# A change to a kernel

A Trainium2 kernel in raw Bass for eight cores. Each change is traced through the code before it is run; then its result is given, and at the end why.

## The inputs

From the reference program:

~~~python
D_MODEL = 1024
BATCH = 1
SEQ = 512
DEPTH = 1
CHUNK = 64
EPS = 1e-6
NEG_INF = -1e30
SSD_EXPAND = 2
D_SSD = SSD_EXPAND * D_MODEL
SSD_HEAD_DIM = 64
SSD_HEADS = D_SSD // SSD_HEAD_DIM
SSD_GROUPS = 4
SSD_STATE = 128
CONV_K = 4
CONV_DIM = D_SSD + 2 * SSD_GROUPS * SSD_STATE
ATTN_HEAD_DIM = 64
ATTN_HEADS = D_MODEL // ATTN_HEAD_DIM
ATTN_KV_HEADS = 4
ROPE_DIM = ATTN_HEAD_DIM // 4
ROPE_THETA = 500000.0
IDX_HEADS = 8
IDX_DIM = 64
DSA_MAX_TOPK = 256
QBLOCK = 128
IN_SIZES = (D_SSD, CONV_DIM, SSD_HEADS,
            ATTN_HEADS * ATTN_HEAD_DIM, ATTN_KV_HEADS * ATTN_HEAD_DIM, ATTN_KV_HEADS * ATTN_HEAD_DIM,
            IDX_HEADS * IDX_DIM, IDX_DIM, IDX_HEADS,
            D_MODEL, D_MODEL)
IN_DIM = sum(IN_SIZES)
PEER_HEADS = 8
PEER_TOPK = 16
N_KEYS = 128
N_EXPERTS = N_KEYS * N_KEYS
PEER_DKEY = 128
PEER_BLOCK = 128
kernel_name = "hybrid_ssd_dsa_peer_adaln_block"
~~~

The reference program's inputs, by name, type and shape, before any split over the cores:

~~~text
x: float32 [1, 512, 1024]
c: float32 [1, 1024]
positions: int32 [1, 512]
w_ada: float32 [1, 1024, 6144]
b_ada: float32 [1, 6144]
g_norm1: float32 [1, 1024]
g_norm2: float32 [1, 1024]
w_in: float32 [1, 1024, 9320]
conv_w: float32 [1, 4, 3072]
conv_b: float32 [1, 3072]
dt_bias: float32 [1, 32]
a_log: float32 [1, 32]
d_skip: float32 [1, 32]
g_ssd: float32 [1, 2048]
q_norm_g: float32 [1, 64]
k_norm_g: float32 [1, 64]
w_ssd_br: float32 [1, 2048, 1024]
w_attn_br: float32 [1, 1024, 1024]
w_out: float32 [1, 1024, 1024]
w_peer_q: float32 [1, 1024, 1024]
peer_subkeys: float32 [1, 8, 2, 128, 64]
peer_u: float32 [1, 16384, 1024]
peer_v: float32 [1, 16384, 1024]
~~~

## The kernel

This version passes the check below. Parts that the changes do not touch are left out, as marked.

~~~python
from contextlib import ExitStack
from itertools import islice
import numpy as np
import concourse.bass as bass
from concourse import mybir
P = 128
CORES = 8
T, D = 512, 1024
OWN = T // CORES
OWN0 = T - OWN
NT, NK = T // P, D // P
EPS = 1e-6
BIG = 1e30
SSD_H, SSD_P, SSD_G, SSD_N = 32, 64, 4, 128
D_SSD = SSD_H * SSD_P
NY = D_SSD // P
GH = SSD_H // SSD_G
NX = (D_SSD + 2 * SSD_G * SSD_N) // P
CONV_K = 4
AH, KVH, DH = 16, 4, 64
HH = AH // 2
IH = 8
TOPK = 128
ROT = 8
ROPE_THETA = 500000.0
PH, PK, NKEYS = 8, 16, 128
QH = PH // 2
C_Z, C_XS, C_B, C_C, C_DT = 0, 2048, 4096, 4608, 5120
C_Q, C_K, C_QI, C_KI, C_WI, C_G = 5152, 6176, 6688, 7200, 7264, 7272
NSMALL = SSD_H + DH + IH
CW = 512
UW = 1024
RING = 8
AC = 512
THIRD = 2 * D
SLOTS = QH * PK
TWO_PI = 2 * np.pi
C1 = 6.28125
C2 = float(np.float32(int((TWO_PI - C1) * 2 ** 21) / 2 ** 21))
C3 = float(np.float32(TWO_PI - C1 - C2))
MAGIC = 12582912.0
PI_F = 3.1415925
OWN_PRODUCTS = ("z0", "z1", "gs", "ga")
ROW_TILES = (3, 8, 12)
ROW_BLOCKS = (("U", 0), ("U", 1), ("V", 0), ("U", 2), ("V", 1), ("U", 3), ("V", 2), ("V", 3))
GATHERS = [(n, PK * j + i) for n, j in ROW_BLOCKS for i in range(PK)]
GATHER_AT = {g: i for i, g in enumerate(GATHERS)}
FIRST_ROUNDS = 6
ATTN0 = 6
TP_BANK = (2, 3, 4, 5, 6, 4, 5, 6, 7)
OUT_UNITS = [(n, j) for n in range(2) for j in (0, 2, 1, 3)]
def unit_names():
    u = []
    for k in range(NK // 2):
        u += [("ada0", 4 * k + i) for i in range(4)] + [("kv", k)]
    rows = iter([("row", j) for j in range(4 * NK)])
    tiles = iter([("b", j) for j in range(4)] + [(f"xs{b}", j) for b in range(SSD_G) for j in range(4)])
    u += [("qi", j) for j in range(4)] + [next(tiles)] + [("q", j) for j in range(4)] + [next(tiles)] + [("q", j) for j in range(4, 8)]
    u += [("c", 0), ("c", 1), next(tiles), ("c", 2), ("c", 3), next(tiles), next(tiles), next(rows), next(tiles), next(rows)]
    for t in range(NY):
        own = OWN_PRODUCTS[t // 4]
        u += list(islice(tiles, 1)) + [(own, 2 * (t % 4)), (own, 2 * (t % 4) + 1)] + list(islice(rows, 2))
    u += [("br_a", j) for j in range(8)] + [("br_s", j) for j in range(16)]
    u += [("out", 4 * n + j) for n, j in OUT_UNITS] + [("pq", j) for j in range(8)]
    return u
SIDE = [("br_a", 7), ("out", OUT_UNITS[0][1]), ("out", OUT_UNITS[1][1])]
ALL_UNITS = unit_names()
KV_UNITS = [u for u in ALL_UNITS if u[0] == "kv"]
UNITS = [u for u in ALL_UNITS if u not in SIDE and u not in KV_UNITS]
UNIT_AT = {n: i for i, n in enumerate(UNITS)}
VEC_ORDER = {u: i for i, u in enumerate(u for u in UNITS if u[0] == "ada0")}
ROW_ORDER = {u: i for i, u in enumerate(u for u in UNITS if u[0] == "row")}
SPLIT = {u: i for i, u in enumerate(u for u in UNITS if u[0] == "b" or u[0].startswith("xs"))}
PE_UNITS = [u for u in ALL_UNITS if u not in SPLIT and u not in VEC_ORDER and u not in ROW_ORDER and u not in KV_UNITS]
LAST = {u[0]: u for u in PE_UNITS}
PE_ORDER = {u: i for i, u in enumerate(u for u in PE_UNITS if LAST[u[0]] != u)}
PACK = (("b_ada", 2 * NK), ("g1", NK), ("conv_w", NX * CONV_K), ("conv_b", NX), ("dt_bias", SSD_H), ("a_log", SSD_H),
        ("d_skip", SSD_H), ("q_g", DH), ("k_g", DH), ("mask_t", NT), ("pos", NT + 1), ("mask", T))
PACK_AT = [(n, sum(w for _, w in PACK[:i]), w) for i, (n, w) in enumerate(PACK)]
PACK_W = sum(w for _, w in PACK)
class Steps:
    def __init__(self, eng, sem):
        self.eng, self.sem, self.n = eng, sem, 0
    def __call__(self, ins):
        ins.then_inc(self.sem, 1)
        self.n += 1
        return ins
    def wait(self, behind=0):
        if self.n > behind:
            self.eng.wait_ge(self.sem, self.n - behind)
def build(nc, A):
    F, R, U32, I32 = mybir.dt.float32, mybir.dt.float32r, mybir.dt.uint32, mybir.dt.int32
    ALU, ACT, AX = mybir.AluOpType, mybir.ActivationFunctionType, mybir.AxisListType
    BASE = 16512
    KB = 1024
    def at(name, shape, kb, dt=F):
        return nc.alloc_sbuf_tensor_at(name, shape, dt, offset=BASE + int(kb * KB))
    cpos = [64 * KB]
    def const(name, shape, dt=F):
        n = 4 * int(np.prod(shape[1:]))
        t = nc.alloc_sbuf_tensor_at(name, shape, dt, offset=BASE + cpos[0])
        cpos[0] += (n + 31) // 32 * 32
        assert cpos[0] <= 85 * KB, name
        return t
    hTh, hTl = at("hTh", [P, NK, T], 0, R), at("hTl", [P, NK, T], 16, R)
    ring = at("ring", [P, RING, UW], 32)
    ident, ones, tri, after = const("ident", [P, P]), const("ones", [P, P]), const("tri", [P, P]), const("after", [P, P])
# ... lines 108 to 110 left out
    mod, cT = const("mod", [P, NK, 2]), const("cT", [P, NK])
# ... lines 112 to 123 left out
    wi = const("wi", [P, IH // 2])
    side0 = nc.alloc_sbuf_tensor_at("side0", [P, UW], F, offset=BASE + cpos[0])
    dt, ad, w_small = const("dt", [P, NT, SSD_H]), const("ad", [P, NT, SSD_H]), const("w_small", [P, NK, NSMALL])
    sm = const("sm", [P, 96])
    xT = at("xT", [P, NK, T], 85)
    kvw = at("kvw", [P, len(KV_UNITS), UW], 182)
    acc = at("acc", [P, 2, AC // 2], 133)
    cTz = at("cTz", [P, NK, 32], 143)
    xsq = at("xsq", [P, NK, T], 101)
    rms = at("rms", [P, 2, T], 149)
    xdec = at("xdec", [P, NT, CW], 85)
    btok = at("btok", [P, NT, SSD_G, SSD_N], 101)
    bT = at("bT", [P, SSD_G, T], 109)
    cacc, xsl = at("cacc", [P, 2, T], 93), at("xsl", [P, 2, T], 97)
    yT = at("yT", [P, NY, OWN], 125)
    rows1 = at("rows1", [P, 2, CW], 129)
    gt1, sh2 = rows1[:, 0], rows1[:, 1]
    whi = at("whi", [P, 2, UW], 117, R)
    wlo = [at("wlo0", [P, UW], 137, R), at("wlo1", [P, UW], 145, R)]
    ada = at("ada", [P, UW], 133)
    st = at("st", [P, CW], 141)
    mT = at("mT", [P, SSD_H, OWN], 149)
    kk = at("kk", [P, NT, KVH + 1, DH], 157)
    qq = at("qq", [P, HH + IH // 2, DH], 162)
    vt = at("vt", [P, NT, KVH * DH], 165)
    kT = at("kT", [P, 2, T], 169)
    kiT = at("kiT", [P, T], 175)
    qT = at("qT", [P, HH // 2, P], 173)
    qiT = at("qiT", [P, 2, P], 177)
    mb = at("mb", [P, T], 180)
    y = at("y", [P, D_SSD // 2], 182)
    z = at("z", [P, D_SSD // 2], 186)
    rr = at("rr", [P, SSD_H, OWN], 182)
    gs, ga = at("gs", [P, CW], 190), at("ga", [P, CW], 192)
    attn = at("attn", [P, HH * DH], 194)
    ctok = at("ctok", [P, CW], 192)
    cacC = at("cacC", [P, SSD_G, OWN], 190)
    adz = at("adz", [P, 2 * NT - 1, SSD_H], 143)
    cC = at("cC", [P, SSD_G, OWN], 206)
    cbm = at("cbm", [P, SSD_G, OWN], 192)
    hsq = at("hsq", [P, NT * KVH + HH, DH], 196)
    rot = at("rot", [P, 4, 32, ROT], 202)
    spl = at("spl", [P, 4, P], 141)
    rl = at("rl", [P, 4, T], 149)
    sco, work = at("sco", [P, T], 196), at("work", [P, T], 198)
    selm, eqm, cum = at("selm", [P, T], 200), at("eqm", [P, T], 202), at("cum", [P, T], 204)
    pm, pexp, pts = at("pm", [P, 2, T], 196), at("pexp", [P, 2, T], 200), at("pts", [P, 2, NT, P], 109)
    ytmp, ysq = at("ytmp", [P, CW], 204), at("ysq", [P, CW], 204)
    rows2 = at("rows2", [P, 4, CW], 157)
    sc2, gt2, g2, xh = (rows2[:, i] for i in range(4))
    attnT = at("attnT", [P, 4, P], 194)
    side = [at("side1", [P, UW], 175), side0, at("side2", [P, UW], 113)]
    mg, mgt, mgT = at("mg", [P, CW], 173), at("mgt", [P, CW], 175), at("mgT", [P, 4, P], 178)
    x1, h2h, h2T = at("x1", [P, CW], 165), at("h2h", [P, CW], 167), at("h2T", [P, 4, P], 169)
    x1sq = at("x1sq", [P, CW], 171)
    subk = at("subk", [P, PH, NKEYS], 149)
    pq, pqT = at("pq", [P, CW], 171), at("pqT", [P, QH, P], 173)
    sc = at("sc", [P, QH, 2, NKEYS], 182)
    h2 = at("h2", [P, D], 186)
    cand, eqa = at("cand", [P, PK, PK], 190), at("eqa", [P, PK, PK], 191)
    v8, i8 = at("v8", [P, QH, 2, PK], 193), at("i8", [P, QH, 2, PK], 193.5, U32)
    if8 = at("if8", [P, QH, 2, PK], 197.5)
    sv, ci = at("sv", [P, QH, PK], 194.25), at("ci", [P, QH, PK], 194.5, U32)
    cab, cabf = at("cab", [P, 2, 8], 194.75, U32), at("cabf", [P, 2, 8], 195)
    sel, idxf = at("sel", [P, 2, 8], 195.25), at("idxf", [P, SLOTS], 195.5)
    idx = at("idx", [P, SLOTS], 196, U32)
    gsm = at("gsm", [P, QH, 4], 196.25)
    gex, dots, gel, coef = (at(n, [P, SLOTS], 196.5 + 0.25 * i) for i, n in enumerate(("gex", "dots", "gel", "coef")))
    place = at("place", [P, 8, OWN], 198)
    outh = at("outh", [P, CW], 200)
    row_kb = [4 * i for i in range(8)] + [85 + 4 * i for i in range(11)] + [32 + 4 * i for i in range(RING)]
    rows = [at(f"row{i}", [P, D], kb) for i, kb in enumerate(row_kb)]
    NB, OVER_RING = len(row_kb), len(row_kb) - RING
    ctx = ExitStack()
    with ctx:
        bank = [ctx.enter_context(nc.psum_tensor(f"bank{i}", [P, 512], F)) for i in range(8)]
        def sem(name):
            return ctx.enter_context(nc.semaphore(name))
# ... lines 202 to 210 left out
        late_in, row_mm, row_out, row_added = sem("late_in"), sem("row_mm"), sem("row_out"), sem("row_added")
# ... lines 212 to 222 left out
        cb_done, m_done, w_done = sem("cb_done"), sem("m_done"), sem("w_done")
        tp_done, tp_out = sem("tp_done"), sem("tp_out")
# ... lines 225 to 228 left out
        pt_out, pv_done, attn_done = sem("pt_out"), sem("pv_done"), sem("attn_done")
# ... lines 230 to 237 left out
        idx_ready, side_in, gexp_done, dot_done = sem("idx_ready"), sem("side_in"), sem("gexp_done"), sem("dot_done")
# ... lines 239 to 241 left out
        N_LATE = 3
        product_done = {"qi": (qi_done, 1), "q": (q_done, 1), "c": (c_done, 1),
                        "br_s": (brs_done, 2), "br_a": (bra_done, 1), "out": (o_done, 1)}
        for b, name in enumerate(OWN_PRODUCTS):
            product_done[name] = (own_done, b + 1)
        def unit(u):
            if u in KV_UNITS:
                return kvw[:, u[1]]
            return side[SIDE.index(u)][:] if u in SIDE else ring[:, UNIT_AT[u] % RING]
        def wait_unit(eng, u):
            if u in SIDE:
                eng.wait_ge(side_in, 16 * len(SIDE))
                return
            if u in KV_UNITS:
                eng.wait_ge(x_in[u[1]], 32)
                return
            i = UNIT_AT[u]
            eng.wait_ge(unit_in[i % RING], 16 * (i // RING + 1))
        def lo_hi(t, h):
            return t[64 * h:64 * h + 64]
        @block.sync
        def _(sp):
            sp.dma_start(cT[:], A["cT"]).then_inc(c_in, 16)
            def load(i):
                if i >= RING:
                    old = UNITS[i - RING]
                    if old in VEC_ORDER:
                        sp.wait_ge(ada_used, VEC_ORDER[old] + 1)
                    elif old in ROW_ORDER:
                        sp.wait_ge(row_added, ROW_ORDER[old] + 1)
                    elif old in SPLIT:
                        sp.wait_ge(w_lo, SPLIT[old] + 1)
                    elif old in PE_ORDER:
                        sp.wait_ge(unit_used, PE_ORDER[old] + 1)
                    else:
                        sp.wait_ge(*product_done[old[0]])
                sp.dma_start(ring[:, i % RING], A["units"][i]).then_inc(unit_in[i % RING], 16)
            x3 = A["xT"].rearrange("p (k t) -> p k t", k=NK)
            for k in range(0, NK, 2):
                sp.dma_start(xT[:, k:k + 2], x3[:, k:k + 2]).then_inc(x_in[k // 2], 16)
            for i in range(4):
                load(i)
            sp.dma_start(pack[:], A["pack"]).then_inc(first_in, 16)
            def load_kv(j):
                sp.wait_ge(x_in[j], 16)
                sp.dma_start(kvw[:, j], A["kv"][j]).then_inc(x_in[j], 16)
            load_kv(0)
            early = UNIT_AT["ada0", 2 * NK - 1] + 1
            for i in range(4, early):
                load(i)
                if i % 4 == 3:
                    load_kv(i // 4)
            sp.dma_start(w_small[:], A["w_small"].rearrange("p (k c) -> p k c", k=NK)).then_inc(small_in, 16)
            for i in range(early, len(UNITS)):
                if UNITS[i] == ("z0", 0):
                    sp.wait_ge(tp_out, 5)
                    sp.dma_start(gssd[:], A["g_ssd"]).then_inc(late_in, 16)
                    sp.dma_start(rows1[:], A["rows1"].rearrange("p (r c) -> p r c", r=2)).then_inc(late_in, 16)
                    sp.dma_start(rows2[:], A["rows2"].rearrange("p (r c) -> p r c", r=4)).then_inc(late_in, 16)
                if UNITS[i] == ("xs2", 0):
                    sp.wait_ge(tp_out, 9)
                    sp.wait_ge(ix_done, 4)
                    sp.wait_ge(cb_done, 1)
                    sp.wait_ge(w_done, 1)
                    for n, u in enumerate(SIDE):
                        sp.dma_start(side[n][:], A["side"][n]).then_inc(side_in, 16)
                if UNITS[i] == ("pq", 0):
                    sp.wait_ge(y_out, SSD_G)
                    sp.dma_start(subk[:], A["subkeys"].rearrange("p (h n) -> p h n", n=NKEYS)).then_inc(subk_in, 16)
                load(i)
            sp.wait_ge(out_made, 1)
            sp.dma_start(A["out"], outh[:]).then_inc(out_done, 16)
            sp.wait_ge(out_done, 16)
        @block.gpsimd
        def _(pool):
            step = Steps(pool, pool_step)
            for t, v in ((eps, EPS), (ident, 0.0), (ones, 1.0), (tri, 1.0), (after, 1.0), (fold, 0.0)):
                step(pool.memset(t[:], v))
            step(pool.iota(iota16[:], [[1, PK]], base=0, channel_multiplier=0, allow_small_or_imprecise_dtypes=True))
            step.wait()
            step(pool.affine_select(out=ident[:], in_=ident[:], compare_op=ALU.not_equal, fill=1.0, base=0,
                                    pattern=[[-1, P]], channel_multiplier=1))
            step(pool.affine_select(out=tri[:], in_=tri[:], compare_op=ALU.is_ge, fill=0.0, base=0,
# ... lines 325 to 327 left out
            for off in (0, 64, -64):
                step.wait()
                step(pool.affine_select(out=fold[:], in_=fold[:], compare_op=ALU.not_equal, fill=1.0, base=off,
                                        pattern=[[-1, P]], channel_multiplier=1))
            step.wait()
            pool.sem_inc(consts_made, 1)
            def low_part(u):
                m = SPLIT[u]
                pool.wait_ge(w_hi, m + 1)
                pool.tensor_tensor(wlo[m % 2][:], unit(u), whi[:, m % 2].bitcast(F), ALU.subtract).then_inc(w_lo, 1)
            for u in UNITS:
                if u in SPLIT:
                    low_part(u)
                elif u in ROW_ORDER:
                    row, k = u[1] // NK, u[1] % NK
                    if k == 0:
                        wait_unit(pool, u)
                        if row:
                            pool.wait_ge(row_mm, row)
                        else:
                            pool.wait_ge(mod_mm, NK // 2)
                        pool.tensor_scalar(ada[:], unit(u), cT[:, 0:1], 0.0, ALU.mult, ALU.add).then_inc(row_added, 1)
                    else:
                        pool.wait_ge(row_scaled, ROW_ORDER[u] - row)
                        pool.wait_ge(row_added, ROW_ORDER[u])
                        pool.tensor_tensor(ada[:], ada[:], unit(u), ALU.add).then_inc(row_added, 1)
            for n, (table, s) in enumerate(GATHERS):
                if table == "U" and s % 8 == 0:
                    pool.wait_ge(idx_ready, s // 8 + 1)
                if n == OVER_RING:
                    pool.wait_ge(pq_done, QH)
                if n >= NB:
                    freed, old = GATHERS[n - NB]
                    if freed == "U":
                        pool.wait_ge(dot_done, old + 1)
                    else:
                        pool.wait_ge(row_used, old + 1)
                pool.indirect_dma_start(out=rows[n % NB][:], out_offset=None, in_=A[table],
                                        in_offset=bass.IndirectOffsetOnAxis(ap=idx[:, s:s + 1], axis=0)
                                        ).then_inc(row_in[n % NB], 16)
        @block.scalar
        def _(act):
            step = Steps(act, act_step)
            act.wait_ge(c_in, 16)
            act.activation(cT[:], cT[:], ACT.Silu).then_inc(cond_done, 1)
            for k in range(NK):
                if k % 2 == 0:
# ... lines 375 to 380 left out
            def high_part(u):
                m = SPLIT[u]
                wait_unit(act, u)
                if m >= 2:
                    act.wait_ge(tile_done, m - 1)
                elif m:
                    act.wait_ge(kv_done, NK // 2 - 1 + NT)
                else:
                    act.wait_ge(kv_done, NK // 2 - 1)
                act.activation(whi[:, m % 2], unit(u), ACT.Copy).then_inc(w_hi, 1)
            tile_unit = list(SPLIT)
            def kv_high(j):
                wait_unit(act, ("kv", j))
                if j >= 2:
                    act.wait_ge(kv_done, j - 1)
                act.activation(whi[:, j % 2], unit(("kv", j)), ACT.Copy).then_inc(kv_hi, 1)
            for n in range(NK // 2):
                act.wait_ge(ada_used, 4 * n + 4)
# ... lines 399 to 426 left out
            act.wait_ge(qi_done, 1)
            act.activation(qq[:, HH:].rearrange("p h d -> p (h d)"), bank[5][:, 0:256], ACT.Copy).then_inc(qi_out, 1)
            act.activation(wi[:], bank[5][:, 256:260], ACT.Copy, scale=float(IH ** -0.5)).then_inc(qi_out, 1)
            act.wait_ge(sp_dve, 1)
# ... lines 431 to 434 left out
            def first_tap(n):
                m = NY + n if n < 4 else n - 4
                act.wait_ge(tile_done, n + 1)
                if n >= 2:
                    act.wait_ge(silu_done, n - 1)
                act.activation(cacc[:, n % 2], bank[n % 2][:], ACT.Identity, scale=convw[:, m, 3:4],
                               bias=convb[:, m:m + 1]).then_inc(tile_first, 1)
                if 0 < n < len(tile_unit) - 2:
                    high_part(tile_unit[n + 2])
            def silu(n):
                act.wait_ge(conv_done, n + 1)
                if n >= 6:
                    act.wait_ge(xt_done, n - 5)
                act.activation(bT[:, n] if n < 4 else xsl[:, n % 2], cacc[:, n % 2], ACT.Silu).then_inc(silu_done, 1)
            tp_dst = [kT[:, 0], kT[:, 1], kiT[:], qT[:].rearrange("p j c -> p (j c)"), qiT[:].rearrange("p j c -> p (j c)")]
            tp_dst += [btok[:, k].rearrange("p g n -> p (g n)") for k in range(NT)]
            def tp_evac(n):
                act.wait_ge(tp_done, n + 1)
                w = 256 if n == 4 else 512
                act.activation(tp_dst[n], bank[TP_BANK[n]][:, 0:w], ACT.Copy).then_inc(tp_out, 1)
# ... lines 455 to 458 left out
            act.wait_ge(q_done, 1)
            act.activation(qq[:, 0:HH].rearrange("p h d -> p (h d)"), bank[6][:], ACT.Copy).then_inc(q_out, 1)
            act.wait_ge(mean_done, 2)
            act.activation(sm[:, 48:56], sm[:, 16:24], ACT.Sqrt).then_inc(root_done, 1)
# ... lines 463 to 485 left out
            for h in range(2):
                act.activation(lo_hi(eacs, h), lo_hi(bank[3], h)[:, 96 + 16 * h:112 + 16 * h], ACT.Exp).then_inc(suf_exp, 1)
            silu(3)
            def scaled_row(j):
                if j % NK:
                    wait_unit(act, ("row", j))
                    act.activation(unit(("row", j)), unit(("row", j)), ACT.Copy, scale=cT[:, j % NK:j % NK + 1]).then_inc(row_scaled, 1)
            scaled_row(1)
            act.wait_ge(ixs_done, 1)
# ... lines 495 to 498 left out
            def state_copy(g):
                act.wait_ge(st_done, g + 1)
                if g:
                    act.wait_ge(yo_done, g)
                act.activation(st[:], bank[5][:], ACT.Copy).then_inc(st_out, 1)
            def y_square(g):
                p0 = slice(64 * (g // 2), 64 * (g // 2) + 64)
                act.wait_ge(yz_done, g + 1)
                if g:
                    act.wait_ge(ysq_done, g)
                act.activation(ysq[p0], y[p0, CW * (g % 2):CW * (g % 2) + CW], ACT.Square,
                               accum_out=sm[p0, 64 + g:65 + g]).then_inc(ysq_done, 1)
            def y_sqrt(g):
                p0 = slice(64 * (g // 2), 64 * (g // 2) + 64)
                act.wait_ge(ysq_done, g + 1)
                act.activation(sm[p0, 72 + g:73 + g], sm[p0, 64 + g:65 + g], ACT.Sqrt, scale=1.0 / CW, bias=eps[p0]).then_inc(root_done, 1)
            def y_transposed(g):
                act.wait_ge(yt_done, g + 1)
                act.activation(yT[:, 4 * g:4 * g + 4].rearrange("p j t -> p (j t)"), bank[6][:, 0:256], ACT.Copy).then_inc(yt_out, 1)
            def own_product(i):
                dst = (z[:, 0:CW], z[:, CW:], gs[:], ga[:])[i]
                act.wait_ge(own_done, i + 1)
                act.activation(dst, bank[3][:], ACT.Silu if i < 2 else ACT.Sigmoid).then_inc(own_out, 1)
            for t in range(NY):
# ... lines 523 to 536 left out
                first_tap(4 + t)
                if t == 1:
                    for n in range(5, 9):
                        tp_evac(n)
                if 0 <= a < HH:
                    act.wait_ge(pt_done, a + 1)
                    if a >= 2:
                        act.wait_ge(pv_done, a - 1)
                    act.activation(pts[:, a % 2].rearrange("p t c -> p (t c)"), bank[4][:], ACT.Copy).then_inc(pt_out, 1)
                if t >= 5 and t % 4 == 1:
                    state_copy((t - 5) // 4)
                silu(4 + t)
                for j in range(2 * t + 2, min(2 * t + 4, 4 * NK)):
                    scaled_row(j)
                if t >= 6 and t % 4 == 2:
                    y_sqrt((t - 6) // 4)
                if t >= 7 and t % 4 == 3:
                    y_transposed((t - 7) // 4)
            own_product(3)
            state_copy(3)
            y_square(3)
            y_sqrt(3)
            y_transposed(3)
            for i in range(2):
                act.wait_ge(quarters_done, 2 + i)
# ... lines 562 to 585 left out
            def best_exp(j):
                act.wait_ge(idx_ready, 2 * j + 2)
                act.activation(gex[:, PK * j:PK * j + PK], sv[:, j], ACT.Exp, bias=gsm[:, j, 0:1],
                               accum_out=gsm[:, j, 1:2]).then_inc(gexp_done, 1)
            def gelu(j):
                act.wait_ge(dot_done, PK * j + PK)
                act.activation(gel[:, PK * j:PK * j + PK], dots[:, PK * j:PK * j + PK], ACT.Gelu).then_inc(gelu_done, 1)
            def places(j):
                act.wait_ge(coef_done, j + 1)
                for s in range(PK * j, PK * j + PK):
                    if s >= 8:
                        act.wait_ge(row_used, s - 7)
                    act.activation(place[:, s % 8], fold[:, 0:OWN], ACT.Copy, scale=coef[:, s:s + 1]).then_inc(placed, 1)
# ... lines 599 to 606 left out
        def _(dve):
            step = Steps(dve, dve_step)
            def do(ins):
                step(ins)
                step.wait()
            def normalise(k):
                step(dve.tensor_tensor(xT[:, k], xT[:, k], rms[:, 1], ALU.mult))
            def kv_low(j):
                dve.wait_ge(kv_hi, j + 1)
                dve.tensor_tensor(wlo[j % 2][:], unit(("kv", j)), whi[:, j % 2].bitcast(F), ALU.subtract).then_inc(kv_lo, 1)
            def h_tiles(n):
                ks = slice(2 * n, 2 * n + 2)
# ... lines 619 to 624 left out
                def shifted(k):
                    dve.scalar_tensor_tensor(xT[:, k], mask[:], mod[:, k, 0:1], xT[:, k], ALU.mult, ALU.add).then_inc(h_ready, 1)
                def low(k):
                    dve.wait_ge(h_hi, k + 1)
                    dve.tensor_tensor(hTl[:, k], xT[:, k], hTh[:, k].bitcast(F), ALU.subtract).then_inc(h_lo, 1)
# ... lines 630 to 643 left out
            dve.wait_ge(cond_done, 1)
            dve.tensor_copy(cTz[:, :, 0:1], cT[:].unsqueeze(2)).then_inc(cond_done, 1)
            for k in range(0, NK, 2):
                dve.wait_ge(sq_done, k + 2)
# ... lines 648 to 674 left out
            NKH = NT * KVH
# ... lines 676 to 734 left out
            def conv(n):
                m = NY + n if n < 4 else n - 4
                dve.wait_ge(tile_first, n + 1)
                for k in range(1, CONV_K):
                    ins = dve.scalar_tensor_tensor(cacc[:, n % 2, k:], bank[n % 2][:, 0:T - k], convw[:, m, 3 - k:4 - k],
                                                   cacc[:, n % 2, k:], ALU.mult, ALU.add)
                    if k < CONV_K - 1:
                        do(ins)
                    else:
                        ins.then_inc(conv_done, 1)
            def index_scores():
                for n in range(4):
                    dve.wait_ge(rl_done, n + 1)
                    if n == 0:
                        ins = dve.tensor_scalar(sco[:], rl[:, 0], wi[:, 0:1], None, ALU.mult)
                    else:
                        ins = dve.scalar_tensor_tensor(sco[:], rl[:, n], wi[:, n:n + 1], sco[:], ALU.mult, ALU.add)
                    do(ins)
                dve.sem_inc(ixs_done, 1)
            def index_mask():
                dve.wait_ge(fold_done, 1)
                do(dve.tensor_tensor(sco[:], bank[6][:], mask[:], ALU.mult))
                dve.sem_inc(ixm_done, 1)
            def index_floor():
                do(dve.tensor_scalar(work[:], mask[:], -1.0, BIG, ALU.add, ALU.mult))
                do(dve.tensor_tensor(sco[:], sco[:], work[:], ALU.add))
# ... lines 761 to 777 left out
            def threshold():
                for h in range(2):
                    step(dve.tensor_copy(lo_hi(other, h), lo_hi(best, 1 - h)[:, ::-1]))
                step.wait()
                do(dve.tensor_tensor(other[:, 1:], best[:, 0:TOPK - 1], other[:, 1:], ALU.min))
                do(dve.tensor_reduce(sm[:, 7:8], work[:, T // 2 + TOPK - 1:], AX.X, ALU.max))
            def select():
                do(dve.tensor_scalar(selm[:], sco[:], sm[:, 7:8], 0.0, ALU.is_gt, ALU.add, accum_out=sm[:, 8:9]))
                do(dve.tensor_scalar(eqm[:], sco[:], sm[:, 7:8], None, ALU.is_equal))
                do(dve.tensor_tensor_scan(cum[:], eqm[:], eqm[:], 0.0, ALU.add, ALU.max))
                do(dve.tensor_scalar(sm[:, 9:10], sm[:, 8:9], -1.0, float(TOPK), ALU.mult, ALU.add))
            def select_rest():
                do(dve.scalar_tensor_tensor(cum[:], cum[:], sm[:, 9:10], eqm[:], ALU.is_le, ALU.mult))
                do(dve.tensor_tensor(selm[:], selm[:], cum[:], ALU.add))
                do(dve.tensor_scalar(mb[:], selm[:], -1.0, BIG, ALU.add, ALU.mult))
                do(dve.tensor_scalar(eqm[:], mask[:], -1.0, BIG, ALU.add, ALU.mult))
                do(dve.tensor_tensor(mb[:], mb[:], eqm[:], ALU.min))
            def mod_row(row, b, n):
                dve.wait_ge(row_mm, n)
                dve.tensor_tensor(row[:], bank[b][:], row[:], ALU.add).then_inc(row_out, 1)
            conv(0)
            dve.wait_ge(q_out, 1)
# ... lines 800 to 826 left out
            def own_pairs():
                dve.wait_ge(cb_done, 1)
                do(dve.tensor_tensor(cbm[64:128], bank[2][64:128, P:P + SSD_G * OWN].rearrange("p (g l) -> p g l", g=SSD_G),
                                     tri[64:128, 64:128].unsqueeze(1).to_broadcast([64, SSD_G, OWN]), ALU.mult))
                for g in range(SSD_G):
                    dve.wait_ge(seg_exp, g + 1)
                    m8 = mT[64:128, GH * g:GH * g + GH]
                    dve.tensor_tensor(m8, m8, cbm[64:128, g].unsqueeze(1).to_broadcast([64, GH, OWN]), ALU.mult).then_inc(m_done, 1)
# ... lines 835 to 851 left out
            def group(g):
                p0 = slice(64 * (g // 2), 64 * (g // 2) + 64)
                return p0, slice(CW * (g % 2), CW * (g % 2) + CW), [sm[p0, c + g:c + g + 1] for c in (64, 68, 72, 76)]
            def y_in(g):
                p0, c, _ = group(g)
                q = g % 2
                dve.wait_ge(yo_done, g + 1)
                do(dve.tensor_tensor(ytmp[p0].rearrange("p (h d) -> p h d", d=SSD_P), bank[5][p0].rearrange("p (h d) -> p h d", d=SSD_P),
                                     eacs[p0, GH * q:GH * q + GH].unsqueeze(2).to_broadcast([64, GH, SSD_P]), ALU.mult))
                do(dve.tensor_tensor(ytmp[p0], bank[6][p0], ytmp[p0], ALU.add))
                do(dve.tensor_tensor(y[p0, c], y[p0, c], ytmp[p0], ALU.add))
                dve.sem_inc(y_out, 1)
                dve.wait_ge(own_out, q + 1)
                dve.tensor_tensor(y[p0, c], y[p0, c], z[p0, c], ALU.mult).then_inc(yz_done, 1)
            def y_norm(g):
                p0, c, (ss, ms, rt, rs) = group(g)
                dve.wait_ge(root_done, g + 4)
                do(dve.reciprocal(rs, rt))
                dve.wait_ge(late_in, 16 * N_LATE)
                dve.scalar_tensor_tensor(y[p0, c], y[p0, c], rs, gssd[p0, c], ALU.mult, ALU.mult).then_inc(yn_done, 1)
            def attention_out():
                dve.wait_ge(exp_done, HH)
                do(dve.reciprocal(sm[:, 32:40], sm[:, 24:32]))
                dve.wait_ge(pv_done, HH)
                dve.tensor_tensor(attn[:].rearrange("p (e j d) -> p e j d", e=2, j=4), bank[7][:].rearrange("p (e j d) -> p e j d", e=2, j=4),
                                  sm[:, 32:40].rearrange("p (j e) -> p e j", e=2).unsqueeze(3).to_broadcast([P, 2, 4, DH]),
                                  ALU.mult).then_inc(attn_done, 1)
# ... lines 879 to 933 left out
            def best_of(j, b):
                for e in range(2):
                    step(dve.max(v8[:, j, e, 8 * b:8 * b + 8], sc[:, j, e]))
                step.wait()
                for e in range(2):
                    step(dve.max_index(i8[:, j, e, 8 * b:8 * b + 8], v8[:, j, e, 8 * b:8 * b + 8], sc[:, j, e]))
                step.wait()
                step(dve.tensor_copy(if8[:, j, :, 8 * b:8 * b + 8], i8[:, j, :, 8 * b:8 * b + 8]))
            def sums(j, n):
                c = cand[:].rearrange("p a b -> p (a b)")[:, 0:n * n]
                do(dve.tensor_tensor(c.rearrange("p (a b) -> p a b", a=n), v8[:, j, 0, 0:n].unsqueeze(2).to_broadcast([P, n, n]),
                                     v8[:, j, 1, 0:n].unsqueeze(1).to_broadcast([P, n, n]), ALU.add))
                return c
            def pick(j, b, row, n, bits):
                o = slice(8 * b, 8 * b + 8)
                do(dve.max(sv[:, j, o], row))
# ... lines 950 to 963 left out
            def choose_first(j):
                dve.wait_ge(sc_out, 2 * j + 2)
                best_of(j, 0)
                pick(j, 0, sums(j, 8), 8, 3)
            def choose_rest(j):
                for e in range(2):
                    step(dve.match_replace(sc[:, j, e], v8[:, j, e, 0:8], sc[:, j, e], -3e38))
                step(dve.tensor_scalar(gsm[:, j, 0:1], sv[:, j, 0:1], -1.0, None, ALU.mult))
                step.wait()
                best_of(j, 1)
                row = sums(j, PK)
                do(dve.match_replace(row, sv[:, j, 0:8], row, -3e38))
                pick(j, 1, row, PK, 4)
            def choose(j):
                choose_first(j)
                choose_rest(j)
            def products(j):
                if j == 0:
                    dve.wait_ge(h2_out, 2)
                for s in range(PK * j, PK * j + PK):
                    n = GATHER_AT["U", s]
                    dve.wait_ge(row_in[n % NB], 16 * (n // NB + 1))
                    r = rows[n % NB][:]
                    dve.tensor_tensor_reduce(out=r, in0=r, in1=h2[:], scale=1.0, scalar=0.0, op0=ALU.mult, op1=ALU.add,
                                             accum_out=dots[:, s:s + 1]).then_inc(dot_done, 1)
            def weights(j):
                c = slice(PK * j, PK * j + PK)
                dve.wait_ge(gexp_done, j + 1)
                do(dve.reciprocal(gsm[:, j, 2:3], gsm[:, j, 1:2]))
                dve.wait_ge(gelu_done, j + 1)
                dve.scalar_tensor_tensor(coef[:, c], gel[:, c], gsm[:, j, 2:3], gex[:, c], ALU.mult, ALU.mult).then_inc(coef_done, 1)
# ... lines 995 to 1007 left out
            do(dve.tensor_tensor(outh[:], bank[2][:], gt2[:], ALU.mult))
            dve.tensor_tensor(outh[:], outh[:], x1[:], ALU.add).then_inc(out_made, 1)
        @block.tensor
        def _(pe):
            pe.wait_ge(consts_made, 1)
            for k in range(0, NK, 2):
                pe.wait_ge(sq_pair, k // 2 + 1)
                ins = pe.matmul(bank[7][:], ones[:], xsq[:, k], start=(k == 0), stop=(k == NK - 2))
            ins.then_inc(ssq_done, 1)
            def mod_row(r, b):
                pe.wait_ge(row_added, NK * (r + 1))
                for h in range(2):
                    ins = pe.matmul(lo_hi(bank[b], h), ones[:, 0:64], ada[:, CW * h:CW * h + CW], start=True, stop=True)
                ins.then_inc(row_mm, 1)
            def free(name, j, ins):
                ins.then_inc(product_done[name][0] if LAST[name] == (name, j) else unit_used, 1)
            def pair(name, j, units, lhs, b, width=CW):
                wait_unit(pe, (name, j))
                n = UW // (2 * width)
                w = unit((name, j)).rearrange("p (k h c) -> p k h c", k=n, h=2)
                for a in range(n):
                    k = n * (j % units) + a
                    for h in range(2):
                        ins = pe.matmul(lo_hi(b, h)[:, 0:width], lhs(k), w[:, a, h], start=(k == 0), stop=(k == n * units - 1))
                free(name, j, ins)
            own = lambda k: h_last[:, k, P - OWN:]
            def ada_unit(n, i):
                wait_unit(pe, ("ada0", 4 * n + i))
                w = unit(("ada0", 4 * n + i)).rearrange("p (f k c) -> p f k c", f=2, k=2)
                for f in range(2):
                    for k in range(2):
                        r = 64 * f + 32 * k
                        ins = pe.matmul(bank[5 + n % 2][r:r + 32, 0:AC // 2], cTz[:, 2 * i + f], w[:, f, k], start=(i == 0), stop=(i == 3))
                ins.then_inc(ada_used, 1)
            def ada_group(n):
                if n >= 2:
                    pe.wait_ge(mod_out, n - 1)
                for i in range(4):
                    ada_unit(n, i)
            def mod_cols(n):
                pe.wait_ge(ada_out, n + 1)
                for i in range(2):
                    ins = pe.transpose(bank[5 + n % 2][:, AC // 2 + i * P:AC // 2 + i * P + P], acc[:, n % 2, i * P:i * P + P], ident[:])
                ins.then_inc(mod_mm, 1)
# ... lines 1052 to 1099 left out
            def tile(n):
                if n >= 2:
                    pe.wait_ge(conv_done, n - 1)
                if n == 0:
                    pe.wait_ge(h_lo, NK)
                pe.wait_ge(w_lo, n + 1)
                hi, lo = (w.rearrange("p (k c) -> p k c", k=NK) for w in (whi[:, n % 2], wlo[n % 2][:]))
                for k in range(NK):
                    for i, (w, a) in enumerate(((hi, hTh), (hi, hTl), (lo, hTh))):
                        ins = pe.matmul(bank[n % 2][:], w[:, k], a[:, k], start=(k == 0 and i == 0), stop=(k == NK - 1 and i == 2))
                ins.then_inc(tile_done, 1)
            def prep_t(n):
# ... lines 1112 to 1120 left out
                else:
                    pe.wait_ge(seg_exp, n - 4)
                    for g in range(SSD_G):
                        ins = pe.transpose(o[:, g * P:(g + 1) * P], bT[:, g, (n - 5) * P:(n - 4) * P], ident[:])
                ins.then_inc(tp_done, 1)
            pe.wait_ge(kv_out, 2 * NT)
            tile(0)
# ... lines 1128 to 1161 left out
            pe.wait_ge(ixs_done, 1)
            pe.matmul(bank[6][:], fold[:], sco[:], start=True, stop=True).then_inc(fold_done, 1)
            pe.wait_ge(ad_done, 1)
            for u in range(NT):
# ... lines 1166 to 1173 left out
            for g in range(SSD_G):
                pe.matmul(bank[4 + g][64:128, :], after[64:128, 64:128], rr[64:128, GH * g:GH * g + GH].rearrange("p h l -> p (h l)"),
                          start=True, stop=True).then_inc(seg_done, 1)
            def x_t(n):
                pe.wait_ge(silu_done, 4 + n + 1)
                if n:
                    pe.wait_ge(xt_out, n)
                else:
                    pe.wait_ge(m_done, 1)
                for t in range(NT):
                    ins = pe.transpose(bank[2][:, t * P:(t + 1) * P], xsl[:, n % 2, t * P:(t + 1) * P], ident[:])
                ins.then_inc(xt_done, 1)
            def state(g):
                pe.wait_ge(xt_out, 4 * g + 4)
                if g:
                    pe.wait_ge(y_out, g)
                else:
                    pe.wait_ge(tp_out, 9)
                for t in range(NT):
                    n = 64 if t == 3 else P
                    ins = pe.matmul(bank[5][:], btok[0:n, t, g], xdec[0:n, t], start=(t == 0), stop=(t == NT - 1))
                ins.then_inc(st_done, 1)
            def y_mm(g):
                pe.wait_ge(st_out, g + 1)
                pe.wait_ge(m_done, g + 1)
                pe.wait_ge(row_out, min(g, 2) + 1)
                if g:
                    pe.wait_ge(yt_out, g)
                o5, o6 = lo_hi(bank[5], g // 2), lo_hi(bank[6], g // 2)
                pe.matmul(o5, cC[:, g], st[:], start=True, stop=True)
                for q in range(GH):
                    ins = pe.matmul(o6[:, q * SSD_P:(q + 1) * SSD_P], mT[64:128, GH * g + q],
                                    xdec[64:128, 3, q * SSD_P:(q + 1) * SSD_P], start=True, stop=True)
                ins.then_inc(yo_done, 1)
            def y_t(g):
                p0 = slice(64 * (g // 2), 64 * (g // 2) + 64)
                pe.wait_ge(yn_done, g + 1)
                for f in range(4):
                    c = CW * (g % 2) + P * f
                    ins = pe.transpose(bank[6][:, OWN * f:OWN * f + OWN], y[p0, c:c + P], ident[p0, p0])
                ins.then_inc(yt_done, 1)
            def scores(n):
                if n:
                    pe.wait_ge(pt_out, n)
                else:
                    pe.wait_ge(tp_out, 9)
                e = slice(64 * (n % 2), 64 * (n % 2) + 64)
                for h in range(2):
                    ins = pe.matmul(lo_hi(bank[4], h), qT[e, n // 2, 64 * h:64 * h + 64], kT[e, h], start=True, stop=True)
                ins.then_inc(s_done, 1)
            def weights_t(n):
                pe.wait_ge(exp_done, n + 1)
                for t in range(NT):
                    ins = pe.transpose(bank[4][:, t * P:(t + 1) * P], pexp[:, n % 2, t * P:(t + 1) * P], ident[:])
                ins.then_inc(pt_done, 1)
            def values(n):
                pe.wait_ge(pt_out, n + 1)
                e, j = n % 2, n // 2
                for h in range(2):
                    o = lo_hi(bank[7], h)[:, (4 * e + j) * DH:(4 * e + j + 1) * DH]
                    kv = 2 * h + e
                    for t in range(NT):
                        ins = pe.matmul(o, pts[:, n % 2, t, 64 * h:64 * h + 64], vt[:, t, kv * DH:(kv + 1) * DH],
                                        start=(t == 0), stop=(t == NT - 1))
                ins.then_inc(pv_done, 1)
            def quarters(o, src, js=range(4)):
                for j in js:
                    ins = pe.transpose(o[:, j * P:(j + 1) * P], src[:, j * P:(j + 1) * P], ident[:])
                ins.then_inc(quarters_done, 1)
            def by_quarter(x):
                return lambda k: x[:, k % 4, 64 * (k // 4):64 * (k // 4) + 64]
            for t in range(NY):
# ... lines 1246 to 1249 left out
                if t == 0:
# ... lines 1251 to 1253 left out
                    for i in range(SSD_G):
                        ins = pe.matmul(bank[2][64:128, P + i * OWN:P + (i + 1) * OWN], bT[:, i, OWN0:T], cC[:, i], start=True, stop=True)
                    ins.then_inc(cb_done, 1)
                if t == 1:
                    for n in range(5, 9):
# ... lines 1259 to 1265 left out
                if t and t % 4 == 0:
                    pe.wait_ge(own_out, t // 4)
                for j in (2 * (t % 4), 2 * (t % 4) + 1):
                    pair(OWN_PRODUCTS[t // 4], j, 8, own, bank[3])
                if t >= 7 and t % 4 == 3:
                    y_t((t - 7) // 4)
                if t in ROW_TILES:
                    if t == ROW_TILES[0]:
                        pe.wait_ge(tp_out, 9)
                    else:
                        pe.wait_ge(yt_out, t // 4 - 1)
                    mod_row(ROW_TILES.index(t), 6)
                if 0 <= a < HH:
                    values(a)
                if t >= 5 and t % 4 == 1:
                    y_mm(g)
                if a == HH:
                    pe.wait_ge(attn_done, 1)
                    quarters(bank[4], attn)
            pe.wait_ge(quarters_out, 1)
            pe.wait_ge(conv_done, 19)
            for j in range(4):
                pair("br_a", j, 8, by_quarter(attnT), bank[0])
            x_t(15)
            for j in range(4, 8):
                pair("br_a", j, 8, by_quarter(attnT), bank[0])
            state(3)
            def br_s(j, parts):
                wait_unit(pe, ("br_s", j))
                w = unit(("br_s", j)).rearrange("p (h c) -> p h c", h=2)
                for i in parts:
                    for h in range(2):
                        ins = pe.matmul(lo_hi(bank[1 + i], h)[:, 0:256], yT[:, j], w[:, h, 256 * i:256 * i + 256], start=(j == 0), stop=(j == 15))
                if 1 in parts:
                    free("br_s", j, ins)
                return ins
            pe.wait_ge(yt_out, 3)
            pe.wait_ge(conv_done, 20)
            for j in range(3):
                br_s(j, (0, 1))
            y_mm(3)
            for j in range(3, 10):
                br_s(j, (0, 1))
            y_t(3)
            for j in range(10, 12):
                br_s(j, (0, 1))
            pe.wait_ge(yt_out, 4)
            for j in range(12, 16):
                ins = br_s(j, (0,))
            ins.then_inc(brs_done, 1)
            for j in range(12, 16):
                br_s(j, (1,))
            pe.wait_ge(own_out, 4)
            pe.wait_ge(mg_done, 1)
            quarters(bank[5], mg, (0, 1))
            mod_row(3, 7)
            pe.wait_ge(mg_done, 2)
            quarters(bank[3], mg, (2, 3))
            for n, j in OUT_UNITS:
                if n == 0:
                    pe.wait_ge(quarters_out, 2 if j == 0 else 3)
                pair("out", 4 * n + j, 4, by_quarter(mgT), bank[(6, 4)[n]], 256)
            pe.wait_ge(x1_sq, 2)
            pe.matmul(bank[3][:, 0:1], fold[:], sm[:, 80:81], start=True, stop=False)
            pe.matmul(bank[3][:, 0:1], fold[:], sm[:, 81:82], start=False, stop=True).then_inc(ss2_done, 1)
            def query(j, i):
                wait_unit(pe, ("pq", 2 * j + i))
                w = unit(("pq", 2 * j + i)).rearrange("p (k h c) -> p k h c", k=4, h=2)
                for a in range(4):
                    k = 4 * (a // 2) + 2 * i + a % 2
                    for h in range(2):
                        ins = pe.matmul(lo_hi(bank[j], h)[:, 0:P], by_quarter(h2T)(k), w[:, a, h], start=(k == 0), stop=(k == NK - 1))
                if i:
                    ins.then_inc(pq_done, 1)
            def query_t(j):
                pe.wait_ge(pq_out, j + 1)
                pe.transpose(bank[4 + j % 2][:, 0:P], pq[:, j * P:(j + 1) * P], ident[:]).then_inc(pqt_done, 1)
            def key_scores(j):
                pe.wait_ge(pqt_out, j + 1)
                if j:
                    pe.wait_ge(sc_out, 2 * j)
                for e in range(2):
                    k = slice(64 * e, 64 * e + 64)
                    for h in range(2):
                        ins = pe.matmul(lo_hi(bank[6 + e], h)[:, 0:NKEYS], pqT[k, j, 64 * h:64 * h + 64], subk[k, QH * h + j],
                                        start=True, stop=True)
                ins.then_inc(sc_done, 1)
# ... lines 1353 to 1382 left out
def lay_out(inp):
# ... lines 1384 to 1386 left out
    def block(w):
        return [w[256 * j:256 * j + 256].reshape(2, P, CW).transpose(1, 0, 2).reshape(P, UW) for j in range(NK // 2)]
    def tiles(w):
        return [w[:, P * j:P * j + P].reshape(NK, P, P).transpose(1, 0, 2).reshape(P, UW) for j in range(4)]
    def pair(lo, hi):
        width = lo.shape[1]
        n = UW // (2 * width)
        w = np.stack([lo, hi], axis=1)
        return [w[n * P * j:n * P * (j + 1)].reshape(n, P, 2, width).transpose(1, 0, 2, 3).reshape(P, UW)
                for j in range(w.shape[0] // (n * P))]
    def halves(w):
        n = w.shape[1] // 2
        return pair(w[:, :n], w[:, n:])
# ... lines 1400 to 1437 left out
        at = np.zeros(T, pos.dtype)
# ... lines 1439 to 1441 left out
        own = np.concatenate([at[OWN0:], at[OWN0:]])
# ... lines 1443 to 1448 left out
def kernel(**inputs):
    import concourse.bacc as bacc
    from concourse.bass_utils import run_bass_kernel_spmd
    maps = lay_out(inputs)
    nc = bacc.Bacc("TRN2", target_bir_lowering=False, num_devices=CORES)
    aps = {n: nc.dram_tensor(n, v.shape, mybir.dt.from_np(v.dtype), kind="ExternalInput").ap() for n, v in maps[0].items()}
    aps["out"] = nc.dram_tensor("out", (P, CW), mybir.dt.float32, kind="ExternalOutput").ap()
    build(nc, aps)
    r = run_bass_kernel_spmd(nc, maps, core_ids=list(range(CORES)))
    outs = [r.results[c]["out"].reshape(2, OWN, CW).transpose(1, 0, 2).reshape(OWN, D) for c in range(CORES)]
    return np.ascontiguousarray(np.concatenate(outs))[None]
~~~

## The check

Each version is built for the chip and then run in the instruction-level simulator with its race detector on. The run must end, and the outputs must be finite and agree with the reference within bounds. A version can fail by a data race, a semaphore race, a deadlock, NaN or inf, wrong values, a read of memory that it has not written, or a refusal by the build. The simulator fills memory that was never written with NaN and refuses most reads of bytes that still belong to an earlier tile.

## Change 1, to the kernel above

~~~diff
--- before.py
+++ after.py
@@ -42,6 +42,8 @@
 PI_F = 3.1415925
 OWN_PRODUCTS = ("z0", "z1", "gs", "ga")
 ROW_TILES = (3, 8, 12)
+ROWS_IN = (2, 2, 2, 1, 1, 3, 2, 3, 2, 3, 3, 3, 3, 0, 0, 0)
+ROWS_TO = [2 + sum(ROWS_IN[:t]) for t in range(NY + 1)]
 ROW_BLOCKS = (("U", 0), ("U", 1), ("V", 0), ("U", 2), ("V", 1), ("U", 3), ("V", 2), ("V", 3))
 GATHERS = [(n, PK * j + i) for n, j in ROW_BLOCKS for i in range(PK)]
 GATHER_AT = {g: i for i, g in enumerate(GATHERS)}
@@ -59,11 +61,12 @@
     u += [("c", 0), ("c", 1), next(tiles), ("c", 2), ("c", 3), next(tiles), next(tiles), next(rows), next(tiles), next(rows)]
     for t in range(NY):
         own = OWN_PRODUCTS[t // 4]
-        u += list(islice(tiles, 1)) + [(own, 2 * (t % 4)), (own, 2 * (t % 4) + 1)] + list(islice(rows, 2))
+        u += list(islice(tiles, 1)) + [(own, 2 * (t % 4)), (own, 2 * (t % 4) + 1)] + list(islice(rows, ROWS_IN[t]))
     u += [("br_a", j) for j in range(8)] + [("br_s", j) for j in range(16)]
     u += [("out", 4 * n + j) for n, j in OUT_UNITS] + [("pq", j) for j in range(8)]
     return u
-SIDE = [("br_a", 7), ("out", OUT_UNITS[0][1]), ("out", OUT_UNITS[1][1])]
+EARLY = [("out", OUT_UNITS[0][1]), ("out", OUT_UNITS[1][1])]
+SIDE = EARLY + [("br_s", j) for j in range(11, 16)]
 ALL_UNITS = unit_names()
 KV_UNITS = [u for u in ALL_UNITS if u[0] == "kv"]
 UNITS = [u for u in ALL_UNITS if u not in SIDE and u not in KV_UNITS]
@@ -140,7 +143,7 @@
     gt1, sh2 = rows1[:, 0], rows1[:, 1]
     whi = at("whi", [P, 2, UW], 117, R)
     wlo = [at("wlo0", [P, UW], 137, R), at("wlo1", [P, UW], 145, R)]
-    ada = at("ada", [P, UW], 133)
+    ada = [at("ada0", [P, UW], 133), at("ada1", [P, UW], 113)]
     st = at("st", [P, CW], 141)
     mT = at("mT", [P, SSD_H, OWN], 149)
     kk = at("kk", [P, NT, KVH + 1, DH], 157)
@@ -172,7 +175,7 @@
     rows2 = at("rows2", [P, 4, CW], 157)
     sc2, gt2, g2, xh = (rows2[:, i] for i in range(4))
     attnT = at("attnT", [P, 4, P], 194)
-    side = [at("side1", [P, UW], 175), side0, at("side2", [P, UW], 113)]
+    side = [at("side1", [P, UW], 175), side0] + [at(f"side{2 + i}", [P, UW], kb) for i, kb in enumerate((109, 165, 169, 196, 200))]
     mg, mgt, mgT = at("mg", [P, CW], 173), at("mgt", [P, CW], 175), at("mgT", [P, 4, P], 178)
     x1, h2h, h2T = at("x1", [P, CW], 165), at("h2h", [P, CW], 167), at("h2T", [P, 4, P], 169)
     x1sq = at("x1sq", [P, CW], 171)
@@ -303,7 +306,11 @@
                     sp.wait_ge(ix_done, 4)
                     sp.wait_ge(cb_done, 1)
                     sp.wait_ge(w_done, 1)
-                    for n, u in enumerate(SIDE):
+                    for n in range(len(EARLY)):
+                        sp.dma_start(side[n][:], A["side"][n]).then_inc(side_in, 16)
+                if UNITS[i] == ("br_a", 2):
+                    sp.wait_ge(pv_done, HH)
+                    for n in range(len(EARLY), len(SIDE)):
                         sp.dma_start(side[n][:], A["side"][n]).then_inc(side_in, 16)
                 if UNITS[i] == ("pq", 0):
                     sp.wait_ge(y_out, SSD_G)
@@ -342,15 +349,18 @@
                     row, k = u[1] // NK, u[1] % NK
                     if k == 0:
                         wait_unit(pool, u)
-                        if row:
-                            pool.wait_ge(row_mm, row)
+                        if row >= 2:
+                            pool.wait_ge(row_mm, row - 1)
+                        elif row:
+                            pool.wait_ge(tp_done, 9)
+                            pool.wait_ge(cb_done, 1)
                         else:
                             pool.wait_ge(mod_mm, NK // 2)
-                        pool.tensor_scalar(ada[:], unit(u), cT[:, 0:1], 0.0, ALU.mult, ALU.add).then_inc(row_added, 1)
+                        pool.tensor_scalar(ada[row % 2][:], unit(u), cT[:, 0:1], 0.0, ALU.mult, ALU.add).then_inc(row_added, 1)
                     else:
                         pool.wait_ge(row_scaled, ROW_ORDER[u] - row)
                         pool.wait_ge(row_added, ROW_ORDER[u])
-                        pool.tensor_tensor(ada[:], ada[:], unit(u), ALU.add).then_inc(row_added, 1)
+                        pool.tensor_tensor(ada[row % 2][:], ada[row % 2][:], unit(u), ALU.add).then_inc(row_added, 1)
             for n, (table, s) in enumerate(GATHERS):
                 if table == "U" and s % 8 == 0:
                     pool.wait_ge(idx_ready, s // 8 + 1)
@@ -546,7 +556,7 @@
                 if t >= 5 and t % 4 == 1:
                     state_copy((t - 5) // 4)
                 silu(4 + t)
-                for j in range(2 * t + 2, min(2 * t + 4, 4 * NK)):
+                for j in range(ROWS_TO[t], ROWS_TO[t + 1]):
                     scaled_row(j)
                 if t >= 6 and t % 4 == 2:
                     y_sqrt((t - 6) // 4)
@@ -1017,7 +1027,7 @@
             def mod_row(r, b):
                 pe.wait_ge(row_added, NK * (r + 1))
                 for h in range(2):
-                    ins = pe.matmul(lo_hi(bank[b], h), ones[:, 0:64], ada[:, CW * h:CW * h + CW], start=True, stop=True)
+                    ins = pe.matmul(lo_hi(bank[b], h), ones[:, 0:64], ada[r % 2][:, CW * h:CW * h + CW], start=True, stop=True)
                 ins.then_inc(row_mm, 1)
             def free(name, j, ins):
                 ins.then_inc(product_done[name][0] if LAST[name] == (name, j) else unit_used, 1)
@@ -1275,6 +1285,8 @@
                     else:
                         pe.wait_ge(yt_out, t // 4 - 1)
                     mod_row(ROW_TILES.index(t), 6)
+                if t == NY - 1:
+                    mod_row(3, 7)
                 if 0 <= a < HH:
                     values(a)
                 if t >= 5 and t % 4 == 1:
@@ -1318,7 +1330,6 @@
             pe.wait_ge(own_out, 4)
             pe.wait_ge(mg_done, 1)
             quarters(bank[5], mg, (0, 1))
-            mod_row(3, 7)
             pe.wait_ge(mg_done, 2)
             quarters(bank[3], mg, (2, 3))
             for n, j in OUT_UNITS:
~~~

### Trace

1. Hunks in order.
 - `ROWS_IN`, `ROWS_TO`: row units per tile trip.
 - `unit_names`: unit order, so ring slots.
 - `EARLY`, `SIDE`: seven side units; `("br_a", 7)` returns to the ring and `br_s` 11 to 15 leave it.
 - `ada`: two buffers, 133 and 113 KB.
 - `side`: seven buffers at 175, `side0`, 109, 165, 169, 196, 200.
 - SP: two early side loads, five later behind `pv_done`; semaphore `side_in`.
 - Pool: `row_mm`, `tp_done`, `cb_done` waits, `ada[row % 2]`.
 - ACT: `scaled_row` range. PE: `mod_row` operand, and `mod_row(3, 7)` moved into trip 15 (bank 7).

2. Row counts. `ROWS_IN` sums to 2+2+2+1+1+3+2+3+2+3+3+3+3 = 30. With the two rows placed before the loop that is 32 = 4·NK. Trip 0 takes rows 2 and 3, trip 3 takes row 8, trip 7 takes 15 to 17, trip 12 takes 29 to 31. `ROWS_TO[0]` is 2, `ROWS_TO[13]` is 32, and ACT scales the same rows in the same trips. The counts agree.

3. Does `mod_row` get its rows in time? Trip 3 needs `row_added` 8, and row 7 is in trip 2. Trip 8 needs 16, row 15 in trip 7. Trip 12 needs 24, row 23 in trip 10. Trip 15 needs 32, row 31 in trip 12. Each is met from an earlier trip.

4. Can the ring lock up? A load of unit i waits for unit i-8. In trip 10 the units are tile 16, two own units, then rows 23, 24, 25. Row 25 waits for row 20 of trip 9, freed by Pool. Row 17 in trip 7 waits for the second own unit of trip 6. `("br_a", 0)` waits for row 31. None needs a later PE trip. Row 16 waits `row_mm` 1 (trip 3) and row 24 waits `row_mm` 2 (trip 8), both earlier. No cycle shows.

5. `ada[1]` occupies 113 to 117, the upper half of `bT` (109 to 117). Its printed PE readers are the transposes counted by `tp_done` and the products ending in `cb_done`. Row 8 waits `tp_done` 9 and `cb_done` 1. Those come in trips 0 and 1 while row 8 is in trip 3, so the wait clears. `pts` ends at 113. Row 2 reuses `ada[0]` behind `row_mm` 1, and row 3 reuses `ada[1]` behind `row_mm` 2. Closed by those waits. The Pool operands are all SBUF, so they are legal.

6. `mod_row(3, 7)` in trip 15 writes bank 7, where `values` accumulates and `attention_out` reads. The branch `a == HH` waits `attn_done` 1. The line defining `a` is left out; with `ATTN0 = 6`, trip 14 is the apparent place. The Trainium skill's PSUM page makes a same-bank overlap of two engines an error, so this wait matters. On the assumption of a = t - 6 it is closed; the assumption is unseen.

7. Late side loads: SP waits `pv_done` 8 before `("br_a", 2)`. All own and row units are already issued, so PE can reach that count. The buffers replace `pts` (109 to 113), `vt` (165 to 169), `kT` (169 to 173), `pm` (196 to 200) and `pexp` (200 to 204). `values(7)` follows `scores(7)` and `weights_t(7)`, so its increment covers these readers. `x1`, `h2h`, `h2T` and the gather rows depend on work after `br_s`. These five hold up.

8. Semaphore count: `wait_unit` asks `side_in` ≥ 16·7 = 112, and seven loads give 112. The two groups share one semaphore, but only the full total is waited for, so an intermediate value cannot mislead. `br_s` 11 is now the first side user. `free` still adds to `brs_done` for unit 15, and `LAST["br_a"]` still adds to `bra_done`. `PE_ORDER` is built from `ALL_UNITS`, so `unit_used` counts stay in step.

9. Which buffer does each side unit get? `unit` returns `side[SIDE.index(u)]`. Before, index 0 was `("br_a", 7)` in `side1` at 175; `out` 0 had `side0` and `out` 2 had 113. Now `SIDE[0]` is `EARLY[0]` = `("out", 0)`, so `out` 0 has 175 to 179. `("out", 2)` has `side0`. The order of the units changed under a fixed first buffer.

10. Does anything write 175 to 179 before `out` 0 is consumed? `mgt` is [P, 512] fp32 at 175 to 177. `mgT` is [P, 4, 128] fp32, 2048 bytes, at 178 to 180. The output stage runs `quarters(bank[5], mg, (0, 1))` and `quarters(bank[3], mg, (2, 3))`. Then for j = 0 it waits `quarters_out` 2 and calls `pair("out", 0, 4, by_quarter(mgT), bank[6], 256)`. The left operand is `mgT`, so its quarters 0 and 1 must be in place first, and these are exactly 178 to 179.

11. The damage in elements: `w` for width 256 is `(k h c)` with k = 2, h = 2. Bytes 3072 to 4095 of the unit are k = 1, h = 1, c = 0 to 255. They hold activations from `mgT` instead of weights, so k = 1 enters the upper half of bank 6 wrong. The 1024 bytes are finite, and no reload follows: the side DMA ran at `("xs2", 0)`. `mgt` spans bytes 0 to 2047, all of k = 0, and destroys those weights too if it is written first; its writing line is left out.

12. Is this instead an unordered access? `mgT` is written after PE's `quarters_done`, which follows `br_s` 11 and its wait for `side_in` 112. So the DMA, the overwrite and PE's read behind `quarters_out` are ordered. For `mgt` the question stays open, since `br_a` no longer waits `side_in`. If it follows `brs_done`, it is ordered. Those lines are left out.

13. Weighing. The certain fault is the overlap of `("out", 0)` in `side1` with `mgT`: an ordered overwrite of live weights by finite numbers, giving a wrong output projection that also feeds the normalisation and expert choice. A data race through `mgt` is possible but rests on an unseen line. Row order, ring, `ada[1]` and the five late buffers hold up on the printed lines. The forecast is finite wrong values, with a race as the alternative.

Verdict before the run: it gives wrong values (chance of passing: 4 in 100).

### Result

The version read memory that it had not written, or went out of bounds.

~~~text
RuntimeError: Attempt to read data for sbuf tensor side1_132 (id: 89) accessed memory that's potentially conflicting with
  - mgt_139 (line 100, 
~~~

## Trying a fix

Steps 9 to 11 found it: `side1_132` (id 89), the buffer read, holds `("out", 0)` at 175 KB. The message names `mgt_139` (line 100) as conflicting and is then cut. The out units need `side0` and 113 KB again, the latter loaded after `ada[1]`'s last read.

~~~diff
--- before.py
+++ after.py
@@ -66,6 +66,6 @@
     u += [("out", 4 * n + j) for n, j in OUT_UNITS] + [("pq", j) for j in range(8)]
     return u
-EARLY = [("out", OUT_UNITS[0][1]), ("out", OUT_UNITS[1][1])]
-SIDE = EARLY + [("br_s", j) for j in range(11, 16)]
+EARLY = [("out", OUT_UNITS[0][1])]
+SIDE = EARLY + [("out", OUT_UNITS[1][1])] + [("br_s", j) for j in range(11, 16)]
 ALL_UNITS = unit_names()
 KV_UNITS = [u for u in ALL_UNITS if u[0] == "kv"]
@@ -176,5 +176,5 @@
     sc2, gt2, g2, xh = (rows2[:, i] for i in range(4))
     attnT = at("attnT", [P, 4, P], 194)
-    side = [at("side1", [P, UW], 175), side0] + [at(f"side{2 + i}", [P, UW], kb) for i, kb in enumerate((109, 165, 169, 196, 200))]
+    side = [side0] + [at(f"side{1 + i}", [P, UW], kb) for i, kb in enumerate((113, 109, 165, 169, 196, 200))]
     mg, mgt, mgT = at("mg", [P, CW], 173), at("mgt", [P, CW], 175), at("mgT", [P, 4, P], 178)
     x1, h2h, h2T = at("x1", [P, CW], 165), at("h2h", [P, CW], 167), at("h2T", [P, 4, P], 169)
@@ -311,4 +311,5 @@
                 if UNITS[i] == ("br_a", 2):
                     sp.wait_ge(pv_done, HH)
+                    sp.wait_ge(row_mm, 4)
                     for n in range(len(EARLY), len(SIDE)):
                         sp.dma_start(side[n][:], A["side"][n]).then_inc(side_in, 16)
~~~

Neither out unit now overlaps `mg`, `mgt` or `mgT`. `row_mm` 4 comes from `mod_row(3, 7)` in trip 15, whose units all precede `("br_a", 2)`, so the new wait should clear, and it orders the load at 113 KB behind PE's reads of `ada[1]`. Seven loads still give 112. The risks are left-out readers of the late buffers, the layout of `A["side"]`, likely built from `SIDE`, and bank 7's unseen lines. A pass is more likely than not. Chance of passing: 80 in 100.

The patched version passed the check.

The run confirms that the moved buffers and the added wait pass together; the patched version was not run on a chip. The patch cures the fault: 175 KB serves no side unit. It gives up the early load of `("out", 2)`, which now waits for `pv_done` 8 and `row_mm` 4, and no run tested that wait alone. That `A["side"]` follows `SIDE` was a guess at left-out lines.

## Why change 1 failed

The check's description decides the case with the message: the simulator refuses most reads of bytes that another tile now holds, and it refused this one.

Before the change `side1` held `("br_a", 7)`, which `br_a` consumes ahead of the output stage. `("out", 0)` had `side0` and `("out", 2)` had 113 KB, both clear of the merge's buffers.

A chip would be harmed (not run): `mgT` is the left operand of the same products, so its bytes must already have replaced weights.

The trace in hindsight. Steps 9 to 11 reached the cause. Step 13 chose the wrong symptom: "an ordered overwrite of live weights by finite numbers, giving a wrong output projection". It assumed that the read would complete. The check says that the simulator "refuses most reads of bytes that still belong to an earlier tile", and `side1`, `mgt` and `mgT` are separate tensors from `at(...)` at overlapping offsets. The read is therefore stopped before any value can be compared.

Step 11 treated the `mgt` overlap as conditional; the message shows that it was met.

The race left open in step 12 was not reported. The patched version removes its premise, because no side buffer lies at 175 KB any more. The recounted rows, ring distances and semaphore totals hold.

To carry over. When a list whose index selects fixed buffers is reordered, check each unit's new byte range against every tensor written between its load and its last read, and check that the load follows the last read of what it overwrites. If a separately allocated tensor has taken those bytes, this simulator refuses most such reads before wrong values can appear.
